# Three-layer network of retention, differential attention, state-space heads and gated feed-forward blocks

A Trainium2 kernel in raw Bass, and a series of changes to it. Each change is traced through the code, then its result is given.

SP streams weight tiles through a four-slot ring; ScalarE and VectorE split each tile into a high and a low part, and TensorE multiplies the parts into PSUM. VectorE evacuates each result, by its printed lines from banks 0 and 1, scaling the input projections by `rstd` or adding the output projections to the stream `x`. Between projections the engines walk one shared plan, `PLAN[layer][slot]`, whose entries include norms, transposes, attention heads and state-space steps, using the other banks and slices of `tmp`. GpSimd sums squares and forms low parts for the mixing and feed-forward inputs. Counting semaphores order everything across engines: each wait names the number of increments that must already have happened.

## The inputs

The reference program's inputs, by name, type and shape:

~~~text
x: float32 [1, 256, 1024]
mem: float32 [1, 256, 1024]
attn_norm_w: float32 [2, 1024]
w_in: float32 [2, 1024, 2560]
w_out: float32 [2, 1024, 1024]
mem_norm_w: float32 [1024]
w_mem_kv: float32 [2, 1024, 512]
mem_q_norm_w: float32 [2, 64]
mem_k_norm_w: float32 [2, 64]
ret_gn_w: float32 [1, 6, 128]
diff_q_norm_w: float32 [1, 64]
diff_k_norm_w: float32 [1, 64]
diff_lambda_q1: float32 [1, 64]
diff_lambda_k1: float32 [1, 64]
diff_lambda_q2: float32 [1, 64]
diff_lambda_k2: float32 [1, 64]
diff_subln_w: float32 [1, 128]
ffn_norm_w: float32 [2, 1024]
w_gate_up: float32 [2, 1024, 5632]
w_down: float32 [2, 2816, 1024]
norm_mix_w_2: float32 [1, 1024]
w_in_2: float32 [1, 1024, 5664]
ssd_conv_w_2: float32 [1, 4, 1536]
ssd_conv_b_2: float32 [1, 1536]
ssd_dt_bias_2: float32 [1, 16]
ssd_a_log_2: float32 [1, 16]
ssd_d_2: float32 [1, 16]
ssd_norm_w_2: float32 [1, 1024]
fox_f_bias_2: float32 [1, 16]
fox_q_norm_w_2: float32 [1, 64]
fox_k_norm_w_2: float32 [1, 64]
w_out_2: float32 [1, 2048, 1024]
norm_ffn_w_2: float32 [1, 1024]
w_up_2: float32 [1, 1024, 5632]
ffn_conv_w_2: float32 [1, 3, 5632]
ffn_conv_b_2: float32 [1, 5632]
w_down_2: float32 [1, 2816, 1024]
~~~

## The kernel

This version passes the check below. Parts that the changes do not touch are left out, as marked.

~~~python
import math
from contextlib import ExitStack
import numpy as np
import concourse.bass as bass
from concourse import mybir
P = 128
T = 256
DM = 1024
KT = DM // P
FF = 2816
FT = FF // P
RING = 4
AHEAD = 3
EPS = 1e-6
MASKED = 1e30
LAMBDA_INIT = 0.8 - 0.6 * math.exp(-0.3)
RET_HEADS = DIFF_HEADS = 6
SSD_HEADS = 16
PHASES = [("kv", 8, [8], 4),
          ("in0", 20, [8], 20), ("oa0", 8, [6], 8), ("ob0", 8, [2], 4), ("up0", 44, [8], 4), ("down0", 24, [8, 8, 6], 12),
          ("in1", 20, [8], 20), ("oa1", 8, [6], 8), ("ob1", 8, [2], 4), ("up1", 44, [8], 4), ("down1", 24, [8, 8, 6], 12),
          ("in2", 45, [8], 45), ("oa2", 16, [8, 6], 16), ("ob2", 8, [2], 4), ("up2", 44, [8], 4), ("down2", 24, [8, 8, 6], 12)]
OUT_INPUTS = {"oa0": [6, 7, 0, 1, 2, 3], "ob0": [4, 5], "oa1": [6, 7, 0, 1, 2, 3], "ob1": [4, 5],
              "oa2": list(range(14)), "ob2": [14, 15]}
SMALL = 44
ORDER = {"in0": [18, 19, 0, 3, 6, 7, 1, 4, 8, 9, 2, 5, 10, 11, 12, 13, 14, 15, 16, 17],
# ... lines 27 to 29 left out
PARAMS = [("attn0", 8), ("attn1", 8), ("mem", 8), ("ffn0", 8), ("ffn1", 8), ("mix2", 8), ("ffn2", 8),
# ... lines 31 to 37 left out
NPARAM = _at
CONSTS = [("ident", 128), ("ones1024", 128), ("ones512", 128), ("ones128", 128), ("ones64", 128),
# ... lines 40 to 44 left out
NCONST = _at
def constants():
    c = np.zeros((P, NCONST), np.float32)
    def put(name, a):
        c[:, CCOL[name]:CCOL[name] + a.shape[1]] = a
# ... lines 50 to 69 left out
    def tile(self, i, c):
        g = self.ring0 + c
        return g % RING, g + self.body * i
    def out(self, i, c):
        return self.out0 + c // self.per + (self.body // self.per) * i
def phases():
    at, out, all_, widths = 0, 0, {}, []
    for name, n, blocks, body in PHASES:
        p = all_[name] = Phase(name, n, blocks, body, at, out)
        at, out = at + n, out + p.outs
        widths += [b * P for b in blocks] * p.outs
    return all_, widths
def plans():
    plan = {0: [[] for _ in range(28)], 1: [[] for _ in range(28)], 2: [[] for _ in range(61)]}
    def at(layer, slot, kind, *key):
        plan[layer][slot].append((kind, *key))
    def norm(layer, slot, tile):
        at(layer, slot, "squares", tile)
        at(layer, slot + 1, "norm", tile)
    def unit(layer, slot, kind, h, maps=1):
        at(layer, slot + 2, "values", kind, h)
        at(layer, slot + 1, "weights", kind, h)
        for m in range(maps):
            at(layer, slot, "scores", kind, h, m)
        for m in range(maps):
            at(layer, slot, "softmax", kind, h, m)
    for n, t in enumerate((22, 23, 26, 27)):
        at(0, n, "turn", t)
    for h in range(RET_HEADS):
        at(0, h, "decays", h)
    norm(0, 0, 20)
    norm(0, 1, 24)
    norm(0, 2, 18)
    for h in range(4):
        unit(0, 4 + h, "mem", h)
    for n, slot in enumerate((5, 6, 9, 10, 13, 14)):
        at(0, slot, "turn", 6 + n)
    for h, slot in enumerate((9, 10, 11, 12, 14, 15)):
        at(0, slot + 1, "ret_out", h)
# ... lines 109 to 144 left out
    for t in range(8):
        at(2, 3 + t, "turn", 8 + t)
    at(2, 13, "cb", 0)
    for s in range(4):
# ... lines 149 to 156 left out
    for j in range(4):
        a = 21 + 6 * j
        at(2, a + 3, "norm", 20 + 2 * j)
        at(2, a + 2, "squares", 20 + 2 * j)
        at(2, a + 5, "norm", 28 + 2 * j)
        at(2, a + 4, "squares", 28 + 2 * j)
        at(2, a + 5, "turn", 36 + 2 * j)
        at(2, a + 6, "turn", 37 + 2 * j)
        for h in range(4):
            unit(2, a + 6 + h, "fox", 4 * j + h)
        for n in range(2):
            at(2, a + 10 + 2 * n, "mix", 8 + 2 * j + n)
    for g, slot in ((0, 28), (1, 36)):
        at(2, slot, "group_norm", g)
        for k in range(4):
            at(2, slot + 1, "mix", 4 * g + k)
    return plan
def program(nc, x_in, mem_in, params_in, consts_in, w, out):
    f32, f32r = mybir.dt.float32, mybir.dt.float32r
    ALU, ACT = mybir.AluOpType, mybir.ActivationFunctionType
    AX = mybir.AxisListType.X
    PH, WIDTH = phases()
    PLAN = plans()
    NRING = len(WIDTH)
    MUL, ADD, SUB = ALU.mult, ALU.add, ALU.subtract
    ds = bass.ds
    with ExitStack() as ctx:
        def sb(name, cols, dt=f32):
            return ctx.enter_context(nc.sbuf_tensor(name, [P, cols], dt))
        def sem(name):
            return ctx.enter_context(nc.semaphore(name))
# ... lines 188 to 213 left out
        bank = [ctx.enter_context(nc.psum_tensor(f"bank{b}", [P, 512], f32)) for b in range(8)]
        normed = tmp[:, 1024:1536]
        def probs(n, layer=0):
            return tmp[:, (n % 2) * 512:(n % 2) * 512 + (384 if layer == 2 else 512)]
        def probs_t(n, layer):
            a = (1536, 2688)[n % 2] if layer == 2 else 1536 + (n % 2) * 512
            return tmp[:, a:a + (384 if layer == 2 else 512)]
        decayed = tmp[:, 2560:2944]
        def ssd_w(h):
            return tmp[:, 1920 + (h % 2) * 384:2304 + (h % 2) * 384]
        gate_s, gate, val, prod = (tmp[:, a:a + 512] for a in (0, 512, 1024, 1536))
        conv_out, tap_c, tap_a, tap_b = (tmp[:, a:a + 512] for a in (512, 1024, 2048, 2560))
        w_loaded = [sem(f"w_loaded{s}") for s in range(RING)]
        hi_done = sem("hi_done")
        lo_done = sem("lo_done")
        tile_done = sem("tile_done")
        out_ready = sem("out_ready")
        par_loaded, con_loaded = sem("par_loaded"), sem("con_loaded")
        x_loaded, mem_loaded = sem("x_loaded"), [sem("mem_loaded0"), sem("mem_loaded1")]
        sq_done, ss_done = sem("sq_done"), sem("ss_done")
        xh_done, xl_done = sem("xh_done"), sem("xl_done")
        ms_done, ln_done, rstd_done = sem("ms_done"), sem("ln_done"), sem("rstd_done")
        halo_zero = sem("halo_zero")
        conv_a, conv_b = sem("conv_a"), sem("conv_b")
        conv_c, conv_d, conv_silu = sem("conv_c"), sem("conv_d"), sem("conv_silu")
        silu_done, prod_done = sem("silu_done"), sem("prod_done")
        ffn_hi, ffn_lo = sem("ffn_hi"), sem("ffn_lo")
        np_sq, np_ms, np_ln, np_rt, np_out = (sem(f"norm_{s}") for s in ("sq", "ms", "ln", "rt", "out"))
        tr_ps, tr_out = sem("tr_ps"), sem("tr_out")
        r_dec, r_s, r_pt, r_o, r_out = (sem(f"ret_{s}") for s in ("dec", "s", "pt", "o", "out"))
        r_gate, r_gated = sem("ret_gate"), sem("ret_gated")
        sm_s, sm_b, sm_m, sm_e = (sem(f"soft_{s}") for s in ("s", "b", "m", "e"))
        sm_r, sm_n, sm_t, sm_pt, sm_o, sm_out = (sem(f"soft_{s}") for s in ("r", "n", "t", "pt", "o", "out"))
        mix_hi, mix_lo = sem("mix_hi"), sem("mix_lo")
        lam_in, lam_ps, lam_e, lam_done = sem("lam_in"), sem("lam_ps"), sem("lam_e"), sem("lam_done")
        small_zero = sem("small_zero")
        dve_small, act_small, pe_small = sem("dve_small"), sem("act_small"), sem("pe_small")
        cb_ps, cb_done = sem("cb_ps"), sem("cb_done")
        ss_bc, ss_b, ss_e, ss_p, ss_y, ss_s, ss_g = (sem(f"ssd_{s}") for s in ("bc", "b", "e", "p", "y", "s", "g"))
        gs_sq, gs_sum = sem("group_sq"), sem("group_sum")
# ... lines 254 to 256 left out
        def tile(buf, k, width=T):
            return buf[:, ds(k * T, width)]
        def two(buf, h):
            return buf[:, h * T:(h + 1) * T]
        def pcol(name, k=0, rows=P):
            return par[0:rows, ds(k + PCOL[name], 1)]
        def cmat(name, width=P):
            return con[:, CCOL[name]:CCOL[name] + width]
        def eps(which, rows=P):
            return par[0:rows, PCOL["eps"] + which:PCOL["eps"] + which + 1]
        def tok(buf, c0, width, tt):
            return buf[:, tt * DM + c0:tt * DM + c0 + width]
        NORMS = [("mem", "kv", act_hi, act_lo), ("attn0", "in0", xw_hi, xw_lo), ("ffn0", "up0", xw_hi, xw_lo),
                 ("attn1", "in1", xw_hi, xw_lo), ("ffn1", "up1", xw_hi, xw_lo), ("mix2", "in2", xw_hi, xw_lo),
                 ("ffn2", "up2", xw_hi, xw_lo)]
        LAST_Q = {0: 1, 1: 3, 2: 5}
        OUT = 1 / (1 - LAMBDA_INIT) ** 2
        SPEC = {(0, 20): ("ones64", 1.0, 0, "memk0", 0), (0, 24): ("ones64", 1.0, 0, "memk1", 0),
# ... lines 275 to 283 left out
        TURN = {(0, 22): (x_tok, 0), (0, 23): (x_tok, P), (0, 26): (x_tok, 2 * P), (0, 27): (x_tok, 3 * P)}
# ... lines 285 to 288 left out
        LG = [math.log(float(np.float32(1.0) - np.float32(2.0) ** np.float32(-5.0 - h))) for h in range(RET_HEADS)]
        DECAY = 28 * T
        SLOPE = [2.0 ** (-8.0 * (h + 1) / DIFF_HEADS) for h in range(DIFF_HEADS)]
        def filled(layer, kind, h):
            if kind == "diff":
                return 6 + h, True
            return (18 if kind == "mem" else 20) + h // 2, h % 2 == 1
        number, so_far = {}, {}
        def count(name, key):
            number[name, key] = so_far.get(name, 0)
            so_far[name] = so_far.get(name, 0) + 1
# ... lines 300 to 308 left out
        def norm_no(layer, t):
            return number["norm", ("norm", layer, t)]
        def norm_of(layer, t):
            for a in (t, t - 1):
                if ("norm", ("norm", layer, a)) in number:
                    return norm_no(layer, a)
            return None
        def arrived(eng, layer, t):
            if t >= 64 or (layer == 0 and 37 <= t < 43):
                if layer == 0:
                    eng.wait_ge(r_out, t - 37 + 2)
                else:
                    eng.wait_ge(sm_out, number["fill", (1, t - 64 + 1)] + 1)
            elif layer == 0 and 20 <= t < 28:
                eng.wait_ge(out_ready, t + 1 - 20 + 0 if t % 2 else t + 2 - 20)
            elif layer == 2 and 8 <= t < 20:
                eng.wait_ge(conv_silu, t - 8 + 1)
            else:
                order = ORDER[f"in{layer}"]
                last = order.index(t)
                eng.wait_ge(out_ready, PH[f"in{layer}"].out0 + last + 1)
        def mixed_tile(eng, layer, k):
# ... lines 331 to 336 left out
            if layer == 2 and k < 8:
                eng.wait_ge(np_out, number["norm", ("group_norm", 2, k // 4)] + 1)
            elif layer == 0 and k < 6:
                eng.wait_ge(r_gated, k // 2 + 1)
            elif layer == 1 and k < 6:
                eng.wait_ge(np_out, norm_no(1, 64 + 6 + k // 2 * 2) + 1)
            else:
                eng.wait_ge(sm_out, number["fill", (layer, t)] + 1)
            return t
        unit_head, unit_ends = {}, {}
        for (name_, key_), n_ in number.items():
            if name_ == "scores":
                unit_head[n_] = number["weights", key_[:3]]
                unit_ends[n_] = key_[1] != "diff" or key_[3] == 1
        @block.sync
        def _(sp):
            def load(ph, i, c, body):
                slot = (ph.ring0 + c) % RING
                g = ph.ring0 + c + body * i
                if not (type(i) is int and g < RING):
                    sp.wait_ge(lo_done, g - RING + 1)
                width = ph.blocks[c % ph.per] * P
                row = (c // ph.per + (body // ph.per) * i) * P
                col = (c % ph.per) * DM
                sp.dma_start(ring_raw[:, slot * DM:slot * DM + width],
                             w[ph.name][ds(row, P), col:col + width]).then_inc(w_loaded[slot], 16)
            sp.dma_start(par[:, :], params_in).then_inc(par_loaded, 16)
            half_w = KT * T // 2
            sp.dma_start(u[:, 0:half_w], mem_in[:, 0:half_w]).then_inc(mem_loaded[0], 16)
            load(PH["kv"], 0, 0, 4)
            sp.dma_start(u[:, half_w:2 * half_w], mem_in[:, half_w:2 * half_w]).then_inc(mem_loaded[1], 16)
            load(PH["kv"], 0, 1, 4)
            sp.dma_start(con[:, :], consts_in).then_inc(con_loaded, 16)
            load(PH["kv"], 0, 2, 4)
            sp.dma_start(x[:, :], x_in).then_inc(x_loaded, 16)
            load(PH["kv"], 0, 3, 4)
            for name, n, _, _ in PHASES:
                ph = PH[name]
                body = 12 if ph.per == 3 else 4
                start = 1 if name == "kv" else 0
                if n // body - start > 1:
                    with sp.Fori(start, n // body) as i:
                        for c in range(body):
                            load(ph, i, c, body)
# ... lines 381 to 386 left out
            for m in range(KT):
                sp.wait_ge(out_ready, last.out0 + m + 1)
                sp.dma_start(out[:, m * T:(m + 1) * T], tile(x, m)).then_inc(stored, 16)
            sp.wait_ge(stored, 16 * KT)
        @block.tensor
        def _(pe):
            mm = nc.tensor.matmul
            def project(ph, i, c, hi, lo, ready):
                slot, g = ph.tile(i, c)
# ... lines 396 to 404 left out
                    kk = part * 8 + k
                    t = ph.inputs[kk]
                    if first and c < ph.per:
                        ready(t)
                    a = slot * DM + k * P
                    w_hi, w_lo = ring_hi[:, a:a + P], ring_lo[:, a:a + P]
                    end = part == ph.per - 1 and k == ph.blocks[part] - 1
                    mm(bank[b][:, 0:T], w_hi, tile(hi, t), start=kk == 0, stop=False)
                    mm(bank[b][:, 0:T], w_hi, tile(lo, t), start=False, stop=False)
                    last = mm(bank[b][:, 0:T], w_lo, tile(hi, t), start=False, stop=end)
                last.then_inc(tile_done, 1)
            def mean_square(q):
                if q == 0:
                    pe.wait_ge(con_loaded, 16)
                pe.wait_ge(ss_done, KT * (q + 1))
                mm(bank[7][:, 0:T], cmat("ones1024"), sqsum, start=True, stop=True).then_inc(ms_done, 1)
            def run(name, hi, lo, ready, q=None, then=None):
                ph = PH[name]
                for c in range(ph.body):
                    project(ph, 0, c, hi, lo, ready)
                    if c == 0 and q is not None:
                        mean_square(q)
                    if then:
                        then(c)
                if ph.turns > 1:
                    with pe.Fori(1, ph.turns) as i:
                        for c in range(ph.body):
                            project(ph, i, c, hi, lo, ready)
            def stream_ready(q):
                return lambda k: pe.wait_ge(xl_done, KT * q + k + 1)
            def mixed_ready(layer):
                return lambda k: pe.wait_ge(mix_lo, number["mix", (layer, k)] + 1)
            def ffn_ready(layer):
                return lambda k: pe.wait_ge(ffn_lo, FT * layer + k + 1)
            issued = {"norm": 0, "turn": 0, "fill": 0, "ret": 0}
            def bank4_free():
                if issued["norm"]:
                    pe.wait_ge(np_ln, issued["norm"])
                if issued["turn"]:
                    pe.wait_ge(tr_out, issued["turn"])
            def norm(layer, t):
                n = norm_no(layer, t)
                pe.wait_ge(np_sq, number["squares", (layer, t)] + 1)
                bank4_free()
                mm(bank[4][:, :], cmat(SPEC[layer, t][0]), normed, start=True, stop=True).then_inc(np_ms, 1)
                issued["norm"] = n + 1
            def group_norm(layer, g):
                pe.wait_ge(gs_sum, 4 * g + 4)
                bank4_free()
                mm(bank[4][:, 0:T], cmat("ones512"), gsum, start=True, stop=True).then_inc(np_ms, 1)
                issued["norm"] += 1
            def turn(layer, t):
                arrived(pe, layer, t)
                bank4_free()
                for tt in range(2):
                    last = nc.tensor.transpose(bank[4][:, tt * P:(tt + 1) * P],
                                               u[:, t * T + tt * P:t * T + (tt + 1) * P], cmat("ident"))
                last.then_inc(tr_ps, 1)
                issued["turn"] += 1
            def keys_first(bk, k_rows, q_rows, done):
                mm(bk[:, 0:T], k_rows[:, 0:P], q_rows[:, 0:T], start=True, stop=True)
                mm(bk[:, T:T + P], k_rows[:, P:T], q_rows[:, P:T], start=True, stop=True).then_inc(done, 1)
            def values_causal(o, v0, v1, p, done):
                mm(o[:, 0:T], v0, p[:, 0:T], start=True, stop=False)
                mm(o[:, P:T], v1, p[:, T:T + P], start=False, stop=True).then_inc(done, 1)
            def ret_scores(layer, h):
                arrived(pe, 0, 3 + h // 2)
                if h == 0:
                    pe.wait_ge(ln_done, 2)
                else:
                    pe.wait_ge(r_pt, h)
                r0 = 64 * (h % 2)
                keys_first(bank[7], u[r0:r0 + 64, (3 + h // 2) * T:(4 + h // 2) * T],
                           u[r0:r0 + 64, (h // 2) * T:(h // 2 + 1) * T], r_s)
            def ret_out(layer, h):
                pe.wait_ge(r_pt, h + 1)
                pe.wait_ge(tr_out, number["turn", (0, 6 + h)] + 1)
                pe.wait_ge(sm_out, 2)
                if h:
                    pe.wait_ge(r_out, h)
                values_causal(bank[6], tok(v_tok, h * P, P, 0), tok(v_tok, h * P, P, 1), decayed, r_o)
            def scores(layer, kind, h, m):
                n = number["scores", (layer, kind, h, m)]
                if kind == "mem":
                    q0, k0, r0 = 18 + h // 2, (20 if layer == 0 else 24) + h // 2, 64 * (h % 2)
                    pe.wait_ge(np_out, norm_of(0, k0) + 1)
                elif kind == "diff":
                    q0, k0, r0 = h, 6 + h, 64 * m
                    pe.wait_ge(np_out, norm_of(1, k0) + 1)
                else:
                    q0, k0, r0 = 20 + h // 2, 28 + h // 2, 64 * (h % 2)
                    pe.wait_ge(np_out, norm_of(2, k0) + 1)
                pe.wait_ge(np_out, norm_of(layer, q0) + 1)
                if layer == 2:
                    pe.wait_ge(sm_e, n)
# ... lines 500 to 508 left out
                last.then_inc(sm_s, 1)
            def weights(layer, kind, h):
                hd = number["weights", (layer, kind, h)]
                n = number["scores", (layer, kind, h, 1 if kind == "diff" else 0)]
                pe.wait_ge(sm_n, hd + 1)
                if hd:
                    pe.wait_ge(sm_pt, hd)
                if layer == 2 and h == 0:
                    pe.wait_ge(cb_done, 2)
# ... lines 518 to 522 left out
            def values(layer, kind, h):
                hd = number["weights", (layer, kind, h)]
                t, full = filled(layer, kind, h)
                f = number["fill", (layer, t)]
                pe.wait_ge(sm_pt, hd + 1)
                if f:
                    pe.wait_ge(sm_out, f)
                o, p = bank[6], probs_t(hd, layer)
                if kind == "diff":
                    pe.wait_ge(tr_out, number["turn", (1, 12 + h)] + 1)
                    values_causal(o, tok(v_tok, h * P, P, 0), tok(v_tok, h * P, P, 1), p, sm_o)
                    return
                o = o[64 * (h % 2):64 * (h % 2) + 64, :]
                if kind == "fox":
                    pe.wait_ge(tr_out, number["turn", (2, 36 + h // 2)] + 1)
                    values_causal(o, tok(v_tok, h * 64, 64, 0), tok(v_tok, h * 64, 64, 1), p, sm_o)
                    return
                c0 = (0 if layer == 0 else 2 * P) + h * 64
                pe.wait_ge(tr_out, number["turn", (0, (22 if layer == 0 else 26) + h // 2)] + 1)
                mm(o[:, 0:T], tok(x_tok, c0, 64, 0), p[:, 0:T], start=True, stop=False)
                mm(o[:, 0:T], tok(x_tok, c0, 64, 1), p[:, T:2 * T], start=False, stop=True).then_inc(sm_o, 1)
            def c_times_b(layer, _):
                bank4_free()
                for g in range(2):
                    arrived(pe, 2, 18 + g)
                    keys_first(bank[4 + g], u[:, (16 + g) * T:(17 + g) * T], u[:, (18 + g) * T:(19 + g) * T], cb_ps)
# ... lines 549 to 559 left out
            def ssd_scores(layer, h):
                if h:
                    pe.wait_ge(ss_b, h)
                pick = con[0:16, CCOL["ident"] + h:CCOL["ident"] + h + 1].to_broadcast([16, P])
                mm(bank[3][:, 0:T], pick, small[0:16, 0:T], start=True, stop=True).then_inc(ss_bc, 1)
# ... lines 565 to 570 left out
            DO = {"norm": norm, "group_norm": group_norm, "turn": turn, "ret_scores": ret_scores, "ret_out": ret_out,
# ... lines 572 to 574 left out
                def then(c):
                    for kind, *key in PLAN[layer][slot0 + c]:
                        if kind in DO:
                            DO[kind](layer, *key)
# ... lines 579 to 594 left out
        def _(act):
            A = nc.scalar.activation
            def split_hi(ph, i, c):
                g0 = ph.ring0 + c + AHEAD
                slot, use, g = g0 % RING, g0 // RING + (ph.body // RING) * i, g0 + ph.body * i
                known = type(i) is int
                if known:
                    if g >= NRING:
                        return
                    use = g // RING
                    slot = g % RING
                width = WIDTH[g] if known else DM
                act.wait_ge(w_loaded[slot], 16 * (use + 1))
                if not (known and g < RING):
                    act.wait_ge(tile_done, g - RING + 1)
                A(ring_hi[:, slot * DM:slot * DM + width], ring_raw[:, slot * DM:slot * DM + width],
                  ACT.Copy).then_inc(hi_done, 1)
            def stream(q, m, src):
                r = KT * q + m
                name, _, hi, _ = NORMS[q]
                if r >= 2:
                    act.wait_ge(ss_done, r - 1)
                if q == 6 and m == 0:
                    act.wait_ge(mix_lo, so_far["mix"])
                A(two(sq, r % 2), tile(src, m), ACT.Square).then_inc(sq_done, 1)
                A(tile(hi, m), tile(src, m), ACT.Copy, scale=pcol(name, m)).then_inc(xh_done, 1)
            def inverse_root(q):
                act.wait_ge(ms_done, q + 1)
                A(logs, bank[7][:, 0:T], ACT.Ln, bias=eps(0)).then_inc(ln_done, 1)
                act.wait_ge(ln_done, q + 1)
                if q:
                    act.wait_ge(out_ready, PH[NORMS[q][1]].out0)
                A(rstd[:, :], logs, ACT.Exp, scale=-0.5).then_inc(rstd_done, 1)
            def run(name, after=None, q=None, unrolled=False, end=None):
                ph = PH[name]
                peeled = ph.turns if unrolled else 1
                for i in range(peeled):
                    for c in range(ph.body):
                        split_hi(ph, i, c)
                        if c == 0 and i == 0 and q is not None:
                            inverse_root(q)
                        if after:
                            after(ph, i, c)
                if peeled < ph.turns:
                    with act.Fori(peeled, ph.turns) as i:
                        for c in range(ph.body):
                            split_hi(ph, i, c)
                            if after:
                                after(ph, i, c)
                if end:
                    end()
# ... lines 646 to 652 left out
            def ffn_split(p, h, f):
                act.wait_ge(prod_done, p + 1)
                A(tile(act_hi, f), two(prod, h), ACT.Copy).then_inc(ffn_hi, 1)
            def silu_gate(p, h, src):
                if not (type(p) is int and p < 2):
                    act.wait_ge(prod_done, p - 1)
                A(two(gate_s, h), src, ACT.Silu).then_inc(silu_done, 1)
# ... lines 660 to 693 left out
            def squares(layer, t):
                n = norm_no(layer, t)
                arrived(act, layer, t + 1 if t < 64 and not (layer == 0 and t >= 37) else t)
                if n:
                    act.wait_ge(np_out, n)
                a = t % 64
                A(normed, u[:, a * T:(a + 2) * T], ACT.Square).then_inc(np_sq, 1)
            def roots(n, width, scale, e):
                act.wait_ge(np_ms, n + 1)
                A(normed[:, 0:width], bank[4][:, 0:width], ACT.Ln, scale=scale, bias=eps(e)).then_inc(np_ln, 1)
                act.wait_ge(np_ln, n + 1)
                A(normed[:, 0:width], normed[:, 0:width], ACT.Exp, scale=-0.5).then_inc(np_rt, 1)
            def norm(layer, t):
                _, scale, e, _, _ = SPEC[layer, t]
                roots(norm_no(layer, t), 512, scale, e)
            def group_norm(layer, g):
                n = number["norm", ("group_norm", layer, g)]
                act.wait_ge(np_out, n)
                roots(n, T, 1.0, 0)
            def turn(layer, t):
                dst, c0 = TURN[layer, t]
                act.wait_ge(tr_ps, number["turn", (layer, t)] + 1)
                A(dst[:, :].rearrange("p (t c) -> p t c", t=2)[:, :, c0:c0 + P],
                  bank[4][:, 0:T].rearrange("p (t c) -> p t c", t=2), ACT.Copy).then_inc(tr_out, 1)
            def decays(layer, h):
                act.wait_ge(con_loaded, 16)
                A(u[:, DECAY + h * 384:DECAY + (h + 1) * 384], cmat("distT", 384), ACT.Exp, scale=LG[h]).then_inc(r_dec, 1)
            def ret_out(layer, h):
                act.wait_ge(r_o, h + 1)
                A(tile(u, 37 + h), bank[6][:, 0:T], ACT.Copy).then_inc(r_out, 1)
            def gate_silu(layer, n):
                arrived(act, 0, 13 + 2 * n)
                a = (12 + 2 * n) * T
                A(u[:, a:a + 2 * T], u[:, a:a + 2 * T], ACT.Silu).then_inc(r_gate, 1)
            def scores(layer, kind, h, m):
# ... lines 729 to 738 left out
                last.then_inc(sm_e, 1)
            def weights(layer, kind, h):
                hd = number["weights", (layer, kind, h)]
                act.wait_ge(sm_t, hd + 1)
                if hd >= 2:
                    act.wait_ge(sm_o, hd - 1)
                width = 512 if kind == "mem" else 384
                A(probs_t(hd, layer)[:, 0:width], bank[5][:, 0:width], ACT.Copy).then_inc(sm_pt, 1)
            def mix(layer, k):
                t = mixed_tile(act, layer, k)
                A(tile(act_hi, k), tile(u, t), ACT.Copy).then_inc(mix_hi, 1)
            def c_times_b(layer, _):
                act.wait_ge(cb_ps, 2)
                for g in range(2):
                    A(cb[:, g * 384:(g + 1) * 384], bank[4 + g][:, 0:384], ACT.Copy).then_inc(cb_done, 1)
            def small_steps(layer, s):
                neg = small[:, T:2 * T]
                if s == 1:
                    act.wait_ge(dve_small, 3)
                    A(neg, neg, ACT.Exp).then_inc(act_small, 1)
                    act.wait_ge(act_small, 1)
                    A(neg, neg, ACT.Ln, bias=eps(3, 64)).then_inc(act_small, 1)
                    A(lam[0:64, 5:6], pcol("a_log", 0, 64), ACT.Exp).then_inc(act_small, 1)
                if s == 3:
                    act.wait_ge(pe_small, 1)
                    A(small_tok[:, :], bank[4][:, 0:256], ACT.Copy).then_inc(act_small, 1)
            def ssd_scores(layer, h):
                act.wait_ge(ss_b, h + 1)
                A(ssd_w(h), ssd_w(h), ACT.Exp).then_inc(ss_e, 1)
            def silu_z(layer, _):
                arrived(act, 2, 7)
                A(u[:, 0:8 * T], u[:, 0:8 * T], ACT.Silu).then_inc(z_silu, 1)
            def ssd_square(layer, t):
# ... lines 772 to 774 left out
                if t == 4:
                    act.wait_ge(np_ms, number["norm", ("group_norm", 2, 0)] + 1)
                A(gsq if t % 4 else gsum, tile(u, 8 + t), ACT.Square).then_inc(gs_sq, 1)
            DO = {"squares": squares, "norm": norm, "group_norm": group_norm, "turn": turn, "decays": decays,
                  "ret_out": ret_out, "gate_silu": gate_silu, "scores": scores, "weights": weights, "mix": mix,
                  "cb": c_times_b, "small": small_steps, "ssd_scores": ssd_scores, "z_silu": silu_z,
                  "ssd_square": ssd_square}
            def follow(layer, slot0, before=None):
                def after(ph, i, c):
                    if before:
                        before(c)
                    for kind, *key in PLAN[layer][slot0 + c]:
                        if kind in DO:
                            DO[kind](layer, *key)
                return after
            act.wait_ge(par_loaded, 16)
            for m in range(KT):
                act.wait_ge(mem_loaded[m // 4], 16)
                stream(0, m, u)
                if m == 4:
                    split_hi(PH["kv"], 0, -AHEAD)
            for g in range(1, AHEAD):
                split_hi(PH["kv"], 0, g - AHEAD)
            def kv_after(ph, i, c):
                if i == 0:
                    act.wait_ge(x_loaded, 16)
                    for m in (2 * c, 2 * c + 1):
                        stream(1, m, x)
            run("kv", kv_after, 0, unrolled=True)
            for layer in range(3):
# ... lines 805 to 817 left out
        def _(pool):
            G = nc.gpsimd
            def squares(q, m):
                r = KT * q + m
                pool.wait_ge(sq_done, r + 1)
                if m == 0:
                    if q:
                        pool.wait_ge(ms_done, q)
                    G.tensor_copy(sqsum, two(sq, r % 2)).then_inc(ss_done, 1)
                else:
                    pool.wait_ge(ss_done, r)
                    G.tensor_tensor(sqsum, sqsum, two(sq, r % 2), ADD).then_inc(ss_done, 1)
            def lo(p, h, f):
                pool.wait_ge(ffn_hi, p + 1)
                G.tensor_tensor(tile(act_lo, f), two(prod, h), tile(act_hi, f).bitcast(f32), SUB).then_inc(ffn_lo, 1)
            def ffn(layer):
                with pool.Fori(0, FT // 2) as i:
                    for h in range(2):
                        lo(FT * layer + 2 * i + h, h, 2 * i + h)
# ... lines 837 to 850 left out
            def mix(layer, k):
                pool.wait_ge(mix_hi, number["mix", (layer, k)] + 1)
                G.tensor_tensor(tile(act_lo, k), tile(u, mixed_tile(None, layer, k)),
                                tile(act_hi, k).bitcast(f32), SUB).then_inc(mix_lo, 1)
# ... lines 855 to 881 left out
        def _(dve):
            V = nc.vector
# ... lines 884 to 900 left out
            def run(name, evac, after=None, q=None, unrolled=False, before_split=None, end=None):
                ph = PH[name]
                peeled = ph.turns if unrolled else 1
                def step(i, c):
                    if c % ph.per == ph.per - 1:
                        if type(i) is int and i == 0 and c == 0 and q is not None:
                            dve.wait_ge(rstd_done, q + 1)
                        dve.wait_ge(tile_done, ph.tile(i, c)[1] + 1)
                        evac(ph, i, c, bank[(ph.out0 + c // ph.per + (ph.body // ph.per * i if type(i) is int else 0)) % 2][:, 0:T])
                    if before_split:
                        before_split(ph, i, c)
                    split_lo(ph, i, c)
                    if after:
                        after(ph, i, c)
                for i in range(peeled):
                    for c in range(ph.body):
                        step(i, c)
                if peeled < ph.turns:
                    with dve.Fori(peeled, ph.turns) as i:
                        for c in range(ph.body):
                            step(i, c)
                if end:
                    end()
            def kv_evac(ph, i, c, ps):
                V.tensor_tensor(tile(u, 20 + ph.out(i, c) - ph.out0), ps, rstd[:, :], MUL).then_inc(out_ready, 1)
            def add_to_x(ph, i, c, ps):
                m = ph.out(i, c) - ph.out0
                V.tensor_tensor(tile(x, m), tile(x, m), ps, ADD).then_inc(out_ready, 1)
            def into_stream(q):
                def after(ph, i, c):
                    if c % ph.per == ph.per - 1:
                        stream_lo(q, ph.out(i, c) - ph.out0, x)
                return after
# ... lines 934 to 951 left out
            def halo_evac(ph, i, c, ps):
                b = c % 2
                V.tensor_tensor(halo[:, b * 264 + 4:b * 264 + 260], ps, rstd[:, :], MUL).then_inc(out_ready, 1)
# ... lines 955 to 975 left out
            def conv_end():
                dve.wait_ge(prod_done, 3 * FT - 1)
                other_taps("conv3", 3, 43, 55, 1, two(conv_out, 1))
            def in_evac(layer):
                def evac(ph, i, c, ps):
                    t = ORDER[ph.name][c]
                    if t == SMALL:
                        dve.wait_ge(ss_done, 6 * KT)
                        dve.wait_ge(rstd_done, 6)
                        V.memset(small, 0.0).then_inc(small_zero, 1)
                        dve.wait_ge(small_zero, 1)
# ... lines 987 to 998 left out
            def norm(layer, t):
                n = norm_no(layer, t)
                _, _, _, name, k = SPEC[layer, t]
                dve.wait_ge(np_rt, n + 1)
                a = t % 64
                if name == "gn":
                    for s in range(2):
                        last = V.scalar_tensor_tensor(tile(u, a + s), tile(u, a + s), pcol(name, k + s),
                                                      two(normed, s), MUL, MUL)
                else:
                    last = V.scalar_tensor_tensor(u[:, a * T:(a + 2) * T], u[:, a * T:(a + 2) * T], pcol(name, k),
                                                  normed, MUL, MUL)
                last.then_inc(np_out, 1)
            def group_norm(layer, g):
                dve.wait_ge(np_rt, number["norm", ("group_norm", layer, g)] + 1)
                for t in range(4 * g, 4 * g + 4):
                    y = tile(u, 8 + t)
                    last = V.scalar_tensor_tensor(y, y, pcol("ssdn", t), normed[:, 0:T], MUL, MUL)
                last.then_inc(np_out, 1)
            def ret_scores(layer, h):
                dve.wait_ge(r_s, h + 1)
                dve.wait_ge(r_dec, h + 1)
                if h:
                    dve.wait_ge(r_o, h)
                V.scalar_tensor_tensor(decayed, bank[7][:, 0:384], 64.0 ** -0.5,
                                       u[:, DECAY + h * 384:DECAY + (h + 1) * 384], MUL, MUL).then_inc(r_pt, 1)
            def gated(layer, n):
                dve.wait_ge(r_gate, n + 1)
                dve.wait_ge(np_out, norm_no(0, 37 + 2 * n) + 1)
                a, g = 37 + 2 * n, 12 + 2 * n
                V.tensor_tensor(u[:, a * T:(a + 2) * T], u[:, a * T:(a + 2) * T], u[:, g * T:(g + 2) * T],
# ... lines 1030 to 1056 left out
            def small_op(*ins):
# ... lines 1058 to 1060 left out
                dve.wait_ge(sm_r, sm_r_count[0])
            def softmax(layer, kind, h, m):
                n = number["scores", (layer, kind, h, m)]
                dve.wait_ge(sm_e, n + 1)
# ... lines 1065 to 1080 left out
            def values(layer, kind, h):
                t, full = filled(layer, kind, h)
                if full:
                    dve.wait_ge(sm_o, number["weights", (layer, kind, h)] + 1)
                    V.tensor_copy(tile(u, t), bank[6][:, 0:T]).then_inc(sm_out, 1)
            def small_steps(layer, s):
# ... lines 1087 to 1092 left out
                if s == 2:
                    dve.wait_ge(act_small, 3)
                    V.scalar_tensor_tensor(dt[0:16], z[0:16], 0.0, neg[0:16], ALU.max, ADD).then_inc(dve_small, 1)
                    V.scalar_tensor_tensor(lg[32:64], z[32:64], 0.0, neg[32:64], ALU.min, SUB).then_inc(dve_small, 1)
# ... lines 1097 to 1103 left out
            def ssd_scores(layer, h):
                s = ssd_w(h)
                if h == 0:
                    dve.wait_ge(act_small, 4)
                    dve.wait_ge(cb_done, 2)
                dve.wait_ge(ss_bc, h + 1)
# ... lines 1110 to 1135 left out
            DO = {"norm": norm, "group_norm": group_norm, "ret_scores": ret_scores, "gated": gated, "scores": scores,
# ... lines 1137 to 1139 left out
                def after(ph, i, c):
                    for kind, *key in PLAN[layer][slot0 + c]:
                        if kind in DO:
                            DO[kind](layer, *key)
# ... lines 1144 to 1151 left out
                split_lo(PH["kv"], 0, g - AHEAD)
            def kv_after(ph, i, c):
                if i == 0:
                    for m in (2 * c, 2 * c + 1):
                        stream_lo(1, m, x)
            run("kv", kv_evac, kv_after, 0, unrolled=True)
            lc = PCOL["lam"]
            for s in range(2):
                last = V.tensor_tensor(lam[0:64, s:s + 1], par[0:64, lc + 2 * s:lc + 2 * s + 1],
                                       par[0:64, lc + 2 * s + 1:lc + 2 * s + 2], MUL)
            last.then_inc(lam_in, 1)
            dve.wait_ge(halo_zero, 1)
            dve.wait_ge(con_loaded, 16)
            for layer in range(3):
                q = LAST_Q[layer]
                if layer == 1:
                    dve.wait_ge(lam_e, 1)
                    V.tensor_scalar(lam[:, 4:5], lam[:, 3:4], lam[:, 2:3], LAMBDA_INIT, SUB, SUB).then_inc(lam_done, 1)
                    dve.wait_ge(lam_done, 1)
                run(f"in{layer}", in_evac(layer), follow(layer, 0), q, before_split=ssd_conv if layer == 2 else None)
                run(f"oa{layer}", add_to_x, follow(layer, PH[f"in{layer}"].n))
                run(f"ob{layer}", add_to_x, into_stream(q + 1), unrolled=True)
                if layer < 2:
                    run(f"up{layer}", swiglu_evac(layer), swiglu_after(layer), q + 1)
                    run(f"down{layer}", add_to_x, into_stream(q + 2), unrolled=True)
            run("up2", halo_evac, None, 6, before_split=conv_before, end=conv_end)
            run("down2", add_to_x, None, unrolled=True)
def column_tiles(a):
    k, n = a.shape
    return np.ascontiguousarray(a.reshape(k // P, P, n // P, P).transpose(2, 1, 0, 3).reshape(n, k))
def features(a):
    return a.reshape(-1, P).T
def kernel(**inputs):
# ... lines 1185 to 1189 left out
    def interleaved(m, n):
        return column_tiles(m).reshape(2, n, P, -1).transpose(1, 0, 2, 3).reshape(2 * n * P, -1)
    def rows(m, name):
        return np.concatenate([m[k * P:(k + 1) * P] for k in OUT_INPUTS[name]])
    def in_order(m, name):
        return column_tiles(np.concatenate([m[:, t * P:(t + 1) * P] for t in ORDER[name]], 1))
# ... lines 1196 to 1210 left out
    def put(name, v):
        par[0:v.shape[0], PCOL[name]:PCOL[name] + v.shape[1]] = v
    def twice(v):
        return np.concatenate([v, v]).reshape(P, 1)
# ... lines 1215 to 1239 left out
    put("eps", np.tile(np.array([[EPS, 64 * EPS, EPS / (1 - LAMBDA_INIT) ** 2, 1.0]], np.float32), (P, 1)))
    put("conv3b", a["ffn_conv_b_2"][0].reshape(2, FT, P).transpose(2, 1, 0).reshape(P, 44))
    def feature_major(m):
        return np.ascontiguousarray(m.reshape(T, KT, P).transpose(2, 1, 0).reshape(P, KT * T))
# ... lines 1244 to 1247 left out
    ap = {n: nc.dram_tensor(n, list(m.shape), mybir.dt.float32, kind="ExternalInput").ap() for n, m in arrays.items()}
    out = nc.dram_tensor("out", [P, KT * T], mybir.dt.float32, kind="ExternalOutput").ap()
# ... lines 1250 to 1254 left out
~~~

## The check

Each version is built for the chip and then run in the instruction-level simulator with its race detector on. The run must end, and the outputs must be finite and agree with the reference within bounds. A version can fail by a data race (a PSUM bank conflict among them), a semaphore race, a deadlock, NaN or inf, wrong values, a read of memory that it has not written, or a refusal by the build. The simulator fills memory that was never written with NaN and refuses most reads of bytes that still belong to an earlier tile.

## Change 1, to the kernel above

~~~diff
--- before.py
+++ after.py
@@ -436,16 +436,21 @@
                 return lambda k: pe.wait_ge(mix_lo, number["mix", (layer, k)] + 1)
             def ffn_ready(layer):
                 return lambda k: pe.wait_ge(ffn_lo, FT * layer + k + 1)
-            issued = {"norm": 0, "turn": 0, "fill": 0, "ret": 0}
+            issued = {"norm": 0, "turn": 0, "weights": 0}
             def bank4_free():
                 if issued["norm"]:
-                    pe.wait_ge(np_ln, issued["norm"])
+                    pe.wait_ge(np_out, issued["norm"])
+            def bank5_free():
                 if issued["turn"]:
                     pe.wait_ge(tr_out, issued["turn"])
+                if issued["weights"]:
+                    pe.wait_ge(sm_pt, issued["weights"])
             def norm(layer, t):
                 n = norm_no(layer, t)
                 pe.wait_ge(np_sq, number["squares", (layer, t)] + 1)
                 bank4_free()
+                if (layer, t) == (2, 20):
+                    pe.wait_ge(act_small, 4)
                 mm(bank[4][:, :], cmat(SPEC[layer, t][0]), normed, start=True, stop=True).then_inc(np_ms, 1)
                 issued["norm"] = n + 1
             def group_norm(layer, g):
@@ -455,9 +460,9 @@
                 issued["norm"] += 1
             def turn(layer, t):
                 arrived(pe, layer, t)
-                bank4_free()
+                bank5_free()
                 for tt in range(2):
-                    last = nc.tensor.transpose(bank[4][:, tt * P:(tt + 1) * P],
+                    last = nc.tensor.transpose(bank[5][:, tt * P:(tt + 1) * P],
                                                u[:, t * T + tt * P:t * T + (tt + 1) * P], cmat("ident"))
                 last.then_inc(tr_ps, 1)
                 issued["turn"] += 1
~~~

TensorE's `turn` now transposes into bank 5 behind a new `bank5_free`, while `bank4_free` waits on `np_out` alone and the norm of (2, 20) also waits on `act_small`. Two things are to be checked: whether ScalarE's `turn` copies from the bank the transposes fill, and whether `bank5_free` holds a transpose until ScalarE has copied every earlier `weights` result out of bank 5.

ScalarE's `turn` lies outside the diff: it waits on `tr_ps` and copies from `bank[4][:, 0:T]`. TensorE's `turn` now fills `bank[5][:, tt * P:(tt + 1) * P]` and raises `tr_ps`. The line `at(0, n, "turn", t)` puts tile 22 first in slot 0 of layer 0. The earliest printed matmul into bank 4 is the norm of tile 20, in slot 1. It waits on `np_sq`, which ScalarE raises in `squares`, queued behind its own copy for tile 22. When `tr_ps` reaches 1, ScalarE therefore reads 256 columns of bank 4 that neither a transpose nor a norm has written, while the transposed data sits in bank 5.

At that first transpose every entry of `issued` is 0, so `bank5_free` waits for nothing, and the first `weights` of the printed `mem` units stands in slot 5. A second fault follows in slot 1: `bank4_free` no longer waits on `tr_out`, so the norm of tile 20 can write bank 4 under the copy for tile 23. The read in slot 0 comes first.

Verdict: it reads memory that it has not written, or goes out of bounds.

Result: the version read memory that it had not written, or went out of bounds.

~~~text
RuntimeError: Attempt to read data for psum tensor bank4 (id: 5) accessed memory that's uninitialized
~~~

## Change 2, to the kernel above

~~~diff
--- before.py
+++ after.py
@@ -439,7 +439,7 @@
             issued = {"norm": 0, "turn": 0, "fill": 0, "ret": 0}
             def bank4_free():
                 if issued["norm"]:
-                    pe.wait_ge(np_ln, issued["norm"])
+                    pe.wait_ge(np_out, issued["norm"])
                 if issued["turn"]:
                     pe.wait_ge(tr_out, issued["turn"])
             def norm(layer, t):
~~~

In `bank4_free`, TensorE now waits for the issued norms on `np_out`, which VectorE raises, instead of `np_ln`, which ScalarE raises. Two things are to be checked: whether `np_out` at that count implies that ScalarE has finished reading bank 4, and whether VectorE can always reach that increment without needing TensorE work that stands behind the wait.

ScalarE's `roots` reads bank 4 in the `Ln` that raises `np_ln`, makes `act.wait_ge(np_ln, n + 1)`, and only then runs the `Exp` that raises `np_rt`. VectorE's `norm` and `group_norm` wait on `np_rt` at `n + 1` and add one to `np_out` each. `issued["norm"]` also grows by one per such matmul. `np_out` at that count thus rests on as many `np_rt`, and those on as many `np_ln`: the bank has been read.

For `norm` the wait adds nothing, since `squares` makes `act.wait_ge(np_out, n)` before it raises the `np_sq` that TensorE awaits. For `turn`, `group_norm` and `c_times_b` the plan decides. TensorE issues `project` and then the entries of `PLAN[layer][slot0 + c]`; VectorE evacuates that tile and ScalarE calls `split_hi`, and both then walk the same list. A counted norm stands earlier in those lists than the wait. VectorE and ScalarE come to it past tiles and entries that TensorE has already passed. Its remaining needs are `np_ms`, from a matmul already issued, then `np_ln` and `np_rt` from ScalarE. Nothing behind TensorE's wait is needed, so no circle forms.

Verdict: it passes the check.

Result: the version passed the check.

## Change 3, to the kernel above

~~~diff
--- before.py
+++ after.py
@@ -470,7 +470,7 @@
             def ret_scores(layer, h):
                 arrived(pe, 0, 3 + h // 2)
                 if h == 0:
-                    pe.wait_ge(ln_done, 2)
+                    pe.wait_ge(rstd_done, 2)
                 else:
                     pe.wait_ge(r_pt, h)
                 r0 = 64 * (h % 2)
~~~

For the first head, `ret_scores` on TensorE now waits for `rstd_done` at 2 instead of `ln_done` at 2 before it writes bank 7. Two things are to be checked: whether `rstd_done` at 2 implies that the `Ln` of `inverse_root(1)` has finished reading bank 7, and whether `rstd_done` can reach 2 without any TensorE work behind this wait.

`inverse_root(1)` runs its `Ln` from `bank[7][:, 0:T]` and raises `ln_done`. It then makes `act.wait_ge(ln_done, q + 1)`, at 2, and only after that issues the `Exp` that raises `rstd_done`. The second increment of `rstd_done` therefore follows the completed `Ln`, and bank 7 has been read before `keys_first` writes it.

That `Exp` needs `ms_done` at 2 and `out_ready` at `PH["in0"].out0`, which is 8. TensorE's `run` issues `mean_square(q)` at `c == 0`, before any `then(c)`, so the matmul is ahead of every plan entry of `in0`. The 8 come from `kv_evac` on the eight `kv` tiles, which TensorE projects earlier still. Moreover `arrived(pe, 0, 3)` stands before the altered line: tile 3 is at index 3 of `ORDER["in0"]`, so it awaits `out_ready` at 12. VectorE passes 8 only after its first `in0` step has made `dve.wait_ge(rstd_done, q + 1)`, with `q` equal to 1. When TensorE reaches the altered wait, `rstd_done` already stands at 2.

Verdict: it passes the check.

Result: the version passed the check.

## Change 4, to the kernel above

~~~diff
--- before.py
+++ after.py
@@ -1161,7 +1161,6 @@
                                        par[0:64, lc + 2 * s + 1:lc + 2 * s + 2], MUL)
             last.then_inc(lam_in, 1)
             dve.wait_ge(halo_zero, 1)
-            dve.wait_ge(con_loaded, 16)
             for layer in range(3):
                 q = LAST_Q[layer]
                 if layer == 1:
~~~

VectorE's own wait on `con_loaded`, placed before its loop over the layers, is removed. Two things are to be checked: whether every VectorE read of `con` comes after some other wait that itself follows the load, and whether the `con_loaded` wait in TensorE's `mean_square` is carried to VectorE through `ms_done` and `rstd_done` before such a read.

The removed line stands after `run("kv", kv_evac, kv_after, 0, unrolled=True)`, so it covered only VectorE work placed behind that call. In the call `q` is 0 and a `kv` tile is one block. The first `step`, with `i` and `c` both 0, therefore makes `dve.wait_ge(rstd_done, q + 1)`, at 1, before the first evacuation. Every VectorE instruction that followed the removed wait also follows this one, whichever of them read `con`.

The first increment of `rstd_done` belongs to the `Exp` of `inverse_root(0)`. It follows `ln_done` at 1, whose `Ln` follows `act.wait_ge(ms_done, q + 1)`, also at 1. That increment of `ms_done` is attached to the matmul of `mean_square(0)`, which TensorE issues behind `pe.wait_ge(con_loaded, 16)`. One copy fills `con` and adds 16, and the Trainium skill's "DMA: Bandwidth & Descriptors" says that the full 16 means all data has landed. The chain from the load through `ms_done`, `ln_done` and `rstd_done` to VectorE is unbroken.

Verdict: it passes the check.

Result: the version passed the check.
